# A change to a kernel

A Trainium2 kernel in raw Bass. Each change is traced through the code before it is run; then its result is given, and at the end why.

## The inputs

From the reference program:

~~~python
D_MODEL = 2048
BATCH = 1
SEQ = 256
DEPTH = 1
N_BRANCH = 4
BRANCH_WIDTH = D_MODEL // 4
LRU_WIDTH = BRANCH_WIDTH
LRU_BLOCKS = 8
LRU_BLOCK_DIM = LRU_WIDTH // LRU_BLOCKS
LRU_CONV = 4
LRU_C = 8.0
POOL_WIDTH = BRANCH_WIDTH
POOL_WINDOWS = (2, 4, 8, 16)
POOL_GROUPS = 4
POOL_GROUP_DIM = POOL_WIDTH // POOL_GROUPS
SCONV_WIDTH = BRANCH_WIDTH
SCONV_K = 3
ATTN_HEADS = 8
HEAD_DIM = BRANCH_WIDTH // ATTN_HEADS
ATTN_WIDTH = ATTN_HEADS * HEAD_DIM
Q_BLOCK = 128
D_FF = 4 * D_MODEL
EPS = 1e-6
IN_SIZES = (LRU_WIDTH, POOL_WIDTH, 3 * SCONV_WIDTH, 3 * ATTN_WIDTH, ATTN_HEADS, N_BRANCH * D_MODEL)
N_IN = sum(IN_SIZES)
HEAD_DIM_2 = 128
DIL_GROUPS = ((128, 1), (512, 4), (2048, 16))
HEADS_PER_DIL_GROUP = 4
N_HEADS_A = HEADS_PER_DIL_GROUP * len(DIL_GROUPS)
N_HEADS_B = 4
WIDTH_A = N_HEADS_A * HEAD_DIM_2
WIDTH_B = N_HEADS_B * HEAD_DIM_2
A_OUT = HEADS_PER_DIL_GROUP * HEAD_DIM_2
D_IN = 3 * WIDTH_A + 3 * WIDTH_B + 2 * D_MODEL
D_FF_2 = 5632
CONV_WIDTH = 3
def setup_inputs(seed=0):
    out = dict(first_inputs(seed))
    for name, value in second_inputs(seed + 1).items():
        if name != "x":
            out[name + "_2"] = value
    return out
def setup_inputs(seed=0):
    import zlib
    import numpy as np
    out = dict(_drawn_inputs(seed))
    spreads = {}
    factors = {'lru_br': 40.266, 'lru_bi': 28.859, 'q_norm_g': 4.137, 'k_norm_g': 4.253, 'conv_b_2': 8.0}
    for name, (base, spread) in spreads.items():
        noise = np.random.default_rng([zlib.crc32(name.encode()), seed]).standard_normal(out[name].shape)
        drawn = base * np.exp(spread * noise) if base else spread * noise
        out[name] = __import__('jax').numpy.asarray(drawn.astype(out[name].dtype))
    for name, factor in factors.items():
        out[name] = (out[name] * factor).astype(out[name].dtype)
    return out
~~~

## The kernel

This version passes the check below. Parts that the changes do not touch are left out, as marked.

~~~python
from contextlib import ExitStack
import numpy as np
import concourse.bass as bass
from concourse import mybir
F32 = mybir.dt.float32
F32R = mybir.dt.float32r
ACT = mybir.ActivationFunctionType
ALU = mybir.AluOpType
AX = mybir.AxisListType
P = 128
S = 256
D = 2048
KT = D // P
# ... lines 14 to 20 left out
HD = 64
# ... lines 22 to 42 left out
def constants():
# ... lines 44 to 46 left out
    ones = np.ones((P, P))
    common = np.concatenate([ident, ones], 1).astype(np.float32)
    same_head = (p // HD == f // HD)
# ... lines 50 to 52 left out
    first = np.concatenate([same_head, mask3, inv], 1).astype(np.float32)
# ... lines 54 to 59 left out
    before01 = np.concatenate([strict, np.ones((P, P))], 1)
    before_neg = np.where(before01 > 0, 0.0, NEG)
    later = (p > f)
    second = np.concatenate(groups + [before01, before_neg, later], 1).astype(np.float32)
# ... lines 64 to 163 left out
def build(nc, A, out):
# ... lines 165 to 168 left out
    with ExitStack() as ctx:
        def sb(name, shape, dt=F32):
            return ctx.enter_context(nc.sbuf_tensor(name, shape, dt))
        def sem(name):
            return ctx.enter_context(nc.semaphore(name))
        raw = sb("raw", [P, RING, 4 * S])
        wh = sb("w_high", [P, RING, 4 * S], F32R)
        wl = sb("w_low", [P, RING, 4 * S], F32R)
        act_a = sb("act_a", [P, KT, 2 * S], F32R)
        act_b = sb("act_b", [P, KT, 2 * S], F32R)
        G = sb("gates", [P, 32, S])
        PJ = sb("proj", [P, 34, S])
        par = sb("params", [P, NPAR])
        common = sb("common", [P, 2 * P])
        cbuf = sb("small_ops", [P, 2192])
        bcopy = sb("bcopy", [P, 2, 2, S])
        summ = sb("summ", [P, 2, 2, S])
        sqt = sb("sqt", [P, 2, 2, S])
        sqacc = sb("sqacc", [P, 2, S])
        rstd = sb("rstd", [P, S])
        rms_buf = sb("rms", [P, S])
        stat = sb("stat", [P, 84])
        wf_s = sb("w_f_split", [P, 2 * KT * HEADS], F32R)
        ps = ctx.enter_context(nc.psum_tensor("ps_gemm", [P, 2, 2, 2 * S], F32))
        pm = ctx.enter_context(nc.psum_tensor("ps_small", [P, 4, 2 * S], F32))
        ident, ones = common[:, 0:P], common[:, P:2 * P]
        wr_bd = cbuf[:, 0:512].rearrange("p (c n) -> p c n", c=4)
        wi_bd = cbuf[:, 512:1024].rearrange("p (c n) -> p c n", c=4)
        pool_w = cbuf[:, 1024:1536].rearrange("p (c n) -> p c n", c=4)
        w_f = cbuf[:, 1536:1664].rearrange("p (k n) -> p k n", k=KT)
        same_head = cbuf[:, 1664:1792]
        mask3 = cbuf[:, 1792:2176]
        inv16 = cbuf[:, 2176:2192]
        dist = cbuf[:, 0:768].rearrange("p (g n) -> p g n", g=GROUPS)
        before01 = cbuf[:, 768:1024]
# ... lines 204 to 209 stand in the diff
        resid = PJ[:, 0:KT, :]
        merged_m = PJ[:, KT:2 * KT, :]
        def pcol(name, i=0):
            c = COL[name]
            if isinstance(i, int):
                return par[:, c + i:c + i + 1]
            return par[:, bass.ds(i + c, 1)]
        MERGE_A = ["mix_a0", "mix_a1", "gates_a2", "mix_a2", "gates_a3"]
        MERGE_B = ["mix_b0", "gates_b1"]
        raw_full = [sem(f"raw_full{s}") for s in range(RING)]
        high_ready = sem("high_ready")
        split_done = sem("split_done")
        w_used = sem("w_used")
        b_copied = sem("b_copied")
        summed = sem("summed")
        epi_done = sem("epi_done")
        step = {k: sem(k) for k in ADDS}
# ... lines 227 to 229 left out
        in_par, in_common, in_c1, in_wf, in_c2, in_p, in_resid = (
            sem("in_" + n) for n in ("params", "common", "consts1", "w_f", "consts2", "p", "resid"))
        cum_out = sem("cum_out")
        in_cum = [sem(f"in_cum{b}") for b in range(2)]
        in_x = [sem(f"in_x{b}") for b in range(len(X_CHUNKS))]
        in_gain = sem("in_gain")
        in_half = [sem(f"in_half{n}") for n in range(4)]
        half_high, half_low, warmed = sem("half_high"), sem("half_low"), sem("warmed")
        stored = sem("stored")
        sq0_ready, sq0_added, hi0, lo0 = sem("sq0_ready"), sem("sq0_added"), sem("hi0"), sem("lo0")
        acc_reset, ssq_ready, rms_ready, rstd_ready = (
            sem("acc_reset"), sem("ssq_ready"), sem("rms_ready"), sem("rstd_ready"))
        act_chain, dve_chain, pool_chain = sem("act_chain"), sem("dve_chain"), sem("pool_chain")
        chain = {"act": 0, "dve": 0, "pool": 0}
        act_gate, pool_gate = sem("act_gate"), sem("pool_gate")
        zeroed, bd_zeroed = sem("zeroed"), sem("bd_zeroed")
        y_high, y_done = sem("y_high"), sem("y_done")
        wf_high, wf_low = sem("wf_high"), sem("wf_low")
        f_logits, f_biased, f_log, cum_ready, cumt_ps, cumt_ready = (
            sem(n) for n in ("f_logits", "f_biased", "f_log", "cum_ready", "cumt_ps", "cumt_ready"))
        nscale_ready, sp_exp = sem("nscale_ready"), sem("sp_exp")
        lru_base, lru_u, lru_ps, lru_act, lru_pre, lru_sqrt, lru_h = (
# ... lines 252 to 257 stand in the diff
            sem(n) for n in ("at_lg", "at_max", "at_exp", "at_ri", "at_p", "at_pt", "at_ptc", "at_o"))
        b_q, b_vps, b_v, b_lg, b_max, b_exp, b_ri, b_p, b_pt, b_ptc, b_o = (
            sem("b_" + n) for n in ("q", "vps", "v", "lg", "max", "exp", "ri", "p", "pt", "ptc", "o"))
        s_q, s_vps, s_v = sem("s_q"), sem("s_vps"), sem("s_v")
        s_z, s_abs, s_ln, s_lnb, s_suf, s_logw, s_w, s_o = (
            sem("s_" + n) for n in ("z", "abs", "ln", "lnb", "suf", "logw", "w", "o"))
        m_high, m_low = sem("m_high"), sem("m_low")
        sq_pair = sem("sq_pair")
        p_high, p_low, in_ple, ple_ps = sem("p_high"), sem("p_low"), sem("in_ple"), sem("ple_ps")
        pn_gain, pn_t, pn_r, pn_high, pn_low, pn_sq, pn_added = (
            sem("pn_" + n) for n in ("gain", "t", "r", "high", "low", "sq", "added"))
        def rows(w):
            return w.rearrange("(t p) n -> p t n", p=P)
        W = {k: rows(A[k]) for k in ("w_in", "w_branch", "w_out", "w_mlp_up", "w_mlp_down", "w_in_2",
                                     "w_branch_a_2", "w_branch_b_2", "w_out_2", "w_up_2", "w_down_2",
                                     "w_ple_in_2", "w_ple_gate_2")}
        x_v = rows(A["x_t"])
# ... lines 275 to 404 left out
        def take(stream, n=None):
            for _ in stream if n is None else range(n):
                if n is not None:
                    next(stream, None)
# ... lines 409 to 443 left out
        p_split = act_a[:, 6:8, :]
        ple_raw, ple_wh, ple_wl = flat(G[:, 16:24, :]), flat(act_a[:, 8:12, :]), flat(act_a[:, 12:16, :])
# ... lines 446 to 518 left out
        def _(pe):
# ... lines 520 to 522 left out
            def piece(ph, x_in, need, i, j, s, need_tile=None):
# ... lines 524 to 533 left out
                for k in range(4):
# ... lines 535 to 541 left out
                    def high_product(t):
                        o = k * S + t * P
                        if folded(ph, j):
                            nc.tensor.matmul(ps[:, g, t, 0:S], wh[:, at, o:o + P], high(x),
                                             start=first, stop=False, skip_group_check=True)
                            nc.tensor.matmul(ps[:, g, t, 0:S], wh[:, at, o:o + P], x[:, S:2 * S],
                                             start=False, stop=False, skip_group_check=True)
                        else:
                            nc.tensor.matmul(ps[:, g, t, :], wh[:, at, o:o + P], x,
                                             start=first, stop=False, skip_group_check=True)
                    def low_product(t):
                        o = k * S + t * P
                        return nc.tensor.matmul(ps[:, g, t, 0:S], wl[:, at, o:o + P], high(x),
                                                start=False, stop=final, skip_group_check=True)
# ... lines 556 to 585 left out
            def ssq(n, ready, value):
# ... lines 587 to 589 left out
                nc.tensor.matmul(pm[:, 3, 0:S], ones, sqacc[:, 0, :], start=True, stop=False)
                nc.tensor.matmul(pm[:, 3, 0:S], ones, sqacc[:, 1, :], start=False, stop=True).then_inc(ssq_ready, 1)
# ... lines 592 to 600 left out
            for j, s in steps(p0):
                piece(p0, from_buf(act_a), None, 0, j, s, need_x)
            def ssq_before(n, ph):
                pe.wait_ge(sq_added, after("sq_added", ph, 0, ph.U - 2) + 2)
                pe.wait_ge(rms_ready, n)
                nc.tensor.matmul(pm[:, 3, 0:S], ones, sqacc[:, 0, :], start=True, stop=False)
                nc.tensor.matmul(pm[:, 3, 0:S], ones, sqacc[:, 1, :], start=False, stop=False)
            def ssq_last(ph):
                g = bank(ph, ph.U - 1)
                pe.wait_ge(squared, after("squared", ph, 0, ph.U - 1))
                nc.tensor.matmul(pm[:, 3, 0:S], ones, sqt[:, g, 0, :], start=False, stop=False)
                nc.tensor.matmul(pm[:, 3, 0:S], ones, sqt[:, g, 1, :], start=False, stop=True).then_inc(ssq_ready, 1)
            def ple(ph):
                pe.wait_ge(p_low, 3 * (ph.half + 1))
                for u in range(2):
                    n, g = unit_no(ph, 0, u), bank(ph, u)
                    pe.wait_ge(summed, n + 1)
                    for t in range(4):
                        o = ps[:, g, t // 2, (t % 2) * S:(t % 2) * S + S]
                        for k in range(2):
                            c = k * 1024 + (4 * u + t) * P
                            x = p_split[:, k, :]
                            nc.tensor.matmul(o, ple_wh[:, c:c + P], high(x), start=(k == 0), stop=False,
                                             skip_group_check=True)
                            nc.tensor.matmul(o, ple_wh[:, c:c + P], x[:, S:2 * S], start=False, stop=False,
                                             skip_group_check=True)
                            last = nc.tensor.matmul(o, ple_wl[:, c:c + P], high(x), start=False, stop=(k == 1),
                                                    skip_group_check=True)
# ... lines 629 to 642 left out
            units(BY["proj_a"], from_buf(act_a))
            pe.wait_ge(wf_low, 1)
            for k in range(KT):
                c = 8 * HEADS * (k // 4) + HEADS * (k % 4)
                nc.tensor.matmul(pm[0:5 * HEADS, 0, 0:S], wf_s[:, c:c + 5 * HEADS], act_a[:, k, 0:S], start=(k == 0),
                                 stop=(k == KT - 1), skip_group_check=True)
                last = nc.tensor.matmul(pm[0:HEADS, 0, 0:S], wf_s[:, c:c + HEADS], act_a[:, k, S:2 * S], start=False,
                                        stop=(k == KT - 1), skip_group_check=True)
            last.then_inc(f_logits, 1)
            fill = straight([(BY["proj_b"], from_buf(act_a), None), (BY["gates_a0"], from_buf(act_a), None),
                             (BY["gates_a1"], from_buf(act_a), None)])
# ... lines 654 to 657 left out
                if c:
                    pe.wait_ge(lru_act, c)
                nc.tensor.matmul(pm[:, 1, 0:S], wr_bd[:, c, :], tile(G, 16), start=True, stop=True)
                nc.tensor.matmul(pm[:, 1, S:2 * S], wi_bd[:, c, :], tile(G, 16), start=True,
                                 stop=True).then_inc(lru_ps, 1)
                pe.wait_ge(pooled, c + 1)
                if c:
                    pe.wait_ge(pool_y, c)
                nc.tensor.matmul(pm[:, 2, 0:S], pool_w[:, c, :], tile(G, 25), start=True,
                                 stop=True).then_inc(pool_ps, 1)
                if c == 0:
                    pe.wait_ge(cum_ready, 1)
                    for q in range(2):
                        last = nc.tensor.transpose(pm[:, 0, 256 + 8 * q:264 + 8 * q],
                                                   PJ[0:HEADS, 32, q * P:q * P + P], ident[0:HEADS, 0:HEADS])
                    last.then_inc(cumt_ps, 1)
                take(fill, 3)
# ... lines 675 to 685 stand in the diff
                    pe.wait_ge(lru_act, BT)
                pe.wait_ge(epi_done, BY["proj_b"].unit0 + 2 + 5 + c // 2)
                for q in range(2):
                    last = nc.tensor.transpose(pm[:, 1, q * P:q * P + P], PJ[:, 28 + c, q * P:q * P + P], ident)
                last.then_inc(at_vps, 1)
                take(fill, 6)
                pe.wait_ge(at_qk, c + 1)
                pe.wait_ge(at_v, c + 1)
                if c:
                    pe.wait_ge(at_ptc, c)
                else:
                    pe.wait_ge(pool_y, BT)
                    pe.wait_ge(rms_ready, 1)
                heads = [slice(HD * e, HD * e + HD) for e in range(2)]
                for e in range(2):
                    nc.tensor.matmul(pm[:, 2 + e, 0:P], G[heads[e], 20, 0:P], G[heads[e], 21, 0:P], start=True,
                                     stop=True)
# ... lines 703 to 726 left out
            for q in range(4):
                if q > 1:
                    units(BY[f"gates_a{q}"], from_buf(act_a))
                def need_y(i, j, s):
                    pe.wait_ge(y_done, 16)
                units(BY[f"mix_a{q}"], lambda i, j, k: act_b[:, 4 * j + k, :], need_y)
# ... lines 733 to 747 left out
            units(BY["w_out"], from_buf(act_a), need_m)
            for g in range(4):
                if g == 0:
                    units(BY["mlp_up0"], from_buf(act_b), after_phase("w_out"),
                          lambda: ssq(1, sq_added, BY["w_out"].count0["sq_added"] + 8 + 2))
                else:
                    units(BY[f"mlp_up{g}"], from_buf(act_b))
                units(BY[f"mlp_down{g}"], from_buf(act_a), after_phase(f"mlp_up{g}"))
            units(BY["slots0"], from_buf(act_b), after_phase("mlp_down3"),
                  lambda: ssq(2, sq_added, BY["mlp_down3"].count0["sq_added"] + 8 + 2))
            units(BY["slots0_end"], from_buf(act_b))
            pe.wait_ge(in_c2, 16)
            fill = straight([(BY[x], from_buf(act_b), None) for x in ("slots1", "slots1_end", "stick", "gates_b0")])
# ... lines 761 to 793 left out
                    for q in range(2):
                        nb = GROUPS * (q + 1)
                        for b in range(nb):
                            g, kt = b // (q + 1), b % (q + 1)
                            last = nc.tensor.matmul(pm[:, 3, q * P:q * P + P], PJ[:, 30 + g, kt * P:kt * P + P],
                                                    probs_t(q)[:, g, kt * P:kt * P + P],
                                                    start=(b == 0), stop=(b == nb - 1))
                    last.then_inc(b_o, 1)
            take(fill, 3)
            for h in range(SLOTS):
                pe.wait_ge(y_high, 20 + h)
                pe.wait_ge(epi_done, BY["stick"].unit0 + 5 + h // 2 + 2)
                pe.wait_ge(s_q, h + 1)
                nc.tensor.matmul(pm[:, 0, 0:S], G[:, 4 + h, 0:P], PJ[:, 20, :], start=True, stop=True)
                nc.tensor.matmul(pm[:, 0, S:S + P], G[:, 4 + h, P:S], PJ[:, 20, P:S], start=True,
                                 stop=True).then_inc(s_z, 1)
                for q in range(2):
# ... lines 811 to 822 stand in the diff
                pe.wait_ge(s_w, h + 1)
                nc.tensor.matmul(pm[:, 2, 0:S], PJ[:, 21, 0:P], PJ[:, 26, :], start=True, stop=False,
                                 skip_group_check=True)
                nc.tensor.matmul(pm[:, 2, P:S], PJ[:, 21, P:S], PJ[:, 27, 0:P], start=False, stop=True,
                                 skip_group_check=True).then_inc(s_o, 1)
                take(fill, 3)
            take(fill)
            for half in range(2):
                if half:
                    units(BY["gates_b1"], from_buf(act_b))
                def need_y2(i, j, s):
                    pe.wait_ge(y_done, 24 if j % 2 else 20)
                units(BY[f"mix_b{half}"], lambda i, j, k: act_a[:, 4 * (j % 2) + k, :], need_y2)
            def need_m2(i, j, s):
                if s < 2:
                    pe.wait_ge(m_low, 12 + 4 * (s + 1))
                else:
                    pe.wait_ge(epi_done, BY["mix_b1"].unit0 + 8 + 2)
            two_units(BY["w_out2_0"], act_b, None, need_m2)
            units(BY["w_out2"], from_buf(act_b))
            units(BY["w_out2_end"], from_buf(act_b))
# ... lines 844 to 848 left out
            def ssq_h():
                pe.wait_ge(pn_added, 1)
                pe.wait_ge(rms_ready, 4)
                for c in range(4):
                    last = nc.tensor.matmul(pm[:, 3, 0:S], ones, G[:, 16 + c, :], start=(c == 0), stop=(c == 3))
                last.then_inc(ssq_ready, 1)
            for g in range(3):
                if g == 0:
                    two_units(BY["ffn_up0_0"], act_a, need_pn(0))
                    units(BY["ffn_up0"], from_buf(act_a), None, ssq_h, None, (0, 2))
                else:
                    units(BY[f"ffn_up{g}"], from_buf(act_a))
                if g == 2:
                    two_units(BY["ffn_down2"], act_b, None, after_phase("ffn_up2"))
                else:
                    units(BY[f"ffn_down{g}"], from_buf(act_b), after_phase(f"ffn_up{g}"))
            units(BY["ffn_down2_end"], from_buf(act_b))
            gap(5, BY["ffn_down2_end"], BY["ple1"], 2)
            two_units(BY["ple_gate_0"], act_a, need_pn(16))
            units(BY["ple_gate"], from_buf(act_a))
            units(BY["ple_gate_end"], from_buf(act_a))
        @block.scalar
        def _(act):
            def link(ins):
                chain["act"] += 1
                ins.then_inc(act_chain, 1)
                act.wait_ge(act_chain, chain["act"])
            def piece(ph, i, j, s):
# ... lines 877 to 881 left out
                nc.scalar.copy(wh[:, at, :], raw[:, at, :]).then_inc(high_ready, 1)
# ... lines 883 to 887 left out
            def copy_half(ph, i, j):
# ... lines 889 to 891 left out
                nc.scalar.copy(bcopy[:, g], ps[:, g, :, S:2 * S]).then_inc(b_copied, 1)
            def epilogue(ph, i, j, copied=False):
# ... lines 894 to 918 left out
                elif k == "resid":
# ... lines 920 to 922 left out
                    for t in range(2):
                        last = nc.scalar.activation(tile(act_b, t0 + t)[:, 0:S], tile(PJ, t0 + t), ACT.Copy,
# ... lines 925 to 927 left out
                elif k == "up":
                    act.wait_ge(acted, after("acted", ph, i, j))
                    apart()
                    nc.scalar.copy(tiles(act_a, t0, 2)[:, :, 0:S], summ[:, g]).then_inc(high_out, 1)
# ... lines 932 to 942 left out
            def stages(ph, i, j):
                k, g, n = ph.kind, bank(ph, j), unit_no(ph, i, j)
                t0 = dst_tile(ph, i, j)
                def high_merged(i, j):
                    buf, t = act_a if k == "branch4s" else act_b, dst_tile(ph, i, j)
                    act.wait_ge(merged, after("merged", ph, i, j))
                    apart()
                    nc.scalar.copy(tiles(buf, t, 2)[:, :, 0:S], tiles(PJ, t + 16, 2)).then_inc(high_out, 1)
# ... lines 951 to 970 left out
                def end():
# ... lines 972 to 975 left out
                    else:
                        apart()
                        nc.scalar.copy(tiles(act_b, t0, 2)[:, :, 0:S], G[:, 30:32, :]).then_inc(high_out, 1)
                return [lambda: epilogue(ph, i, j), base, lambda: None, end]
            def square(src, g, value):
                act.wait_ge(sq_added, value)
                apart()
                nc.scalar.activation(sqt[:, g], src, ACT.Square).then_inc(squared, 1)
# ... lines 984 to 1000 left out
            nc.scalar.preload_act_table(ACT.Square)
            p0, pa = BY["proj_0"], BY["proj_a"]
            def first_half(j, s):
                at = slot(p0, j, s)
                act.wait_ge(in_half[2 * s + j], 16)
                nc.scalar.copy(wh[:, at, 0:2 * S], raw[:, at, 0:2 * S]).then_inc(half_high, 1)
            def second_half(j, s):
                at = slot(p0, j, s)
                act.wait_ge(raw_full[at], 16)
                nc.scalar.copy(wh[:, at, 2 * S:4 * S], raw[:, at, 2 * S:4 * S]).then_inc(high_ready, 1)
            for s in range(4):
# ... lines 1012 to 1017 left out
                for k in range(4 * s, 4 * s + 4):
# ... lines 1019 to 1022 left out
                    nc.scalar.activation(act_a[:, k, 0:S], G[:, k, :], ACT.Copy,
# ... lines 1024 to 1029 left out
                nc.scalar.activation(tiles(G, 16 + 4 * s, 4), tiles(G, 4 * s, 4), ACT.Square).then_inc(sq0_ready, 1)
# ... lines 1031 to 1040 left out
            nc.scalar.copy(wf_high_part, w_f4).then_inc(wf_high, 1)
# ... lines 1042 to 1045 left out
            link(nc.scalar.activation(stat[:, 0:4], lam, ACT.Abs))
            link(nc.scalar.activation(stat[:, 4:8], stat[:, 0:4], ACT.Exp, scale=-1.0))
# ... lines 1048 to 1053 left out
            link(nc.scalar.activation(G[0:HEADS, 30, :], PJ[0:HEADS, 32, :], ACT.Abs))
            link(nc.scalar.activation(G[0:HEADS, 30, :], G[0:HEADS, 30, :], ACT.Exp, scale=-1.0))
            nc.scalar.activation(G[0:HEADS, 30, :], G[0:HEADS, 30, :], ACT.Ln, bias=1.0).then_inc(f_log, 1)
            act.wait_ge(nscale_ready, 1)
            for c in range(BT):
# ... lines 1059 to 1069 left out
                act.wait_ge(lru_act, c + 1)
                nc.scalar.activation(tile(G, 19), tile(G, 17), ACT.Exp, scale=stat[:, 12 + c:13 + c])
                nc.scalar.activation(tile(G, 20), tile(G, 17), ACT.Tanh,
                                     scale=stat[:, 12 + c:13 + c]).then_inc(lru_pre, 1)
                act.wait_ge(pool_ps, c + 1)
                nc.scalar.activation(tile(G, 26), pm[:, 2, 0:S], ACT.Copy,
                                     scale=pcol("pool_scale", c)).then_inc(pool_y, 1)
                take(fill, 2)
                nc.scalar.preload_act_table(ACT.Sqrt)
                act.wait_ge(lru_sqrt, 2 * c + 1)
                nc.scalar.activation(tile(G, 21), tile(G, 21), ACT.Sqrt).then_inc(lru_sqrt, 1)
                take(fill, 2)
                act.wait_ge(lru_h, c + 1)
                nc.scalar.copy(act_b[:, c, 0:S], tile(G, 22)).then_inc(y_high, 1)
                act.wait_ge(pool_y, c + 1)
                nc.scalar.copy(act_b[:, 4 + c, 0:S], tile(G, 26)).then_inc(y_high, 1)
                act.wait_ge(sc_y, c + 1)
# ... lines 1087 to 1094 stand in the diff
                if c:
                    act.wait_ge(at_qk, c)
                nc.scalar.activation(G[:, 18:20, :].rearrange("p o n -> p (o n)"), pm[:, 0, :], ACT.Sqrt,
                                     scale=1.0 / HD, bias=eps_t).then_inc(at_rms, 1)
                take(fill, 7)
                nc.scalar.preload_act_table(ACT.Exp)
                act.wait_ge(at_max, c + 1)
                sv = flat3(G, 26)
                for e in range(2):
                    nc.scalar.activation(sv[:, e, 0:P], sv[:, e, 0:P], ACT.Exp, bias=stat[:, 36 + e:37 + e],
                                         accum_out=stat[:, 40 + e:41 + e])
                    last = nc.scalar.activation(sv[:, e, P:3 * P], sv[:, e, P:3 * P], ACT.Exp,
                                                bias=stat[:, 38 + e:39 + e], accum_out=stat[:, 42 + e:43 + e])
                last.then_inc(at_exp, 1)
                act.wait_ge(at_ri, c + 1)
                for e in range(2):
                    nc.scalar.activation(sv[:, e, 0:P], sv[:, e, 0:P], ACT.Copy, scale=stat[:, 60 + e:61 + e])
# ... lines 1112 to 1116 left out
                link(nc.scalar.copy(G[:, 23, :], pm[:, 0, 0:S]))
                nc.scalar.copy(act_b[:, 12 + c, 0:S], G[:, 23, :]).then_inc(y_high, 1)
# ... lines 1119 to 1130 left out
            def early_high(last_gates, buf, n):
                gates = BY[last_gates]
                act.wait_ge(w_used, end_piece(gates, gates.bodies - 1, gates.U - 1))
                for t in range(n):
                    nc.scalar.copy(buf[:, t, 0:S], PJ[:, 16 + t, :]).then_inc(m_high, 1)
# ... lines 1136 to 1142 left out
            early = early_high("gates_a3", act_a, 12)
# ... lines 1144 to 1160 left out
            for half in range(2):
                f = ((7, 11), (5, 6))[half]
                for e in range(2):
                    h = 2 * half + e
                    take(fill, f[0])
                    act.wait_ge(b_max, h + 1)
                    nc.scalar.activation(probs(0), probs(0), ACT.Exp, bias=stat[:, 36:37], accum_out=stat[:, 38:39])
                    nc.scalar.activation(probs(1), probs(1), ACT.Exp, bias=stat[:, 37:38],
                                         accum_out=stat[:, 39:40]).then_inc(b_exp, 1)
                    act.wait_ge(b_ri, h + 1)
                    nc.scalar.activation(probs(0), probs(0), ACT.Copy, scale=stat[:, 40:41])
                    nc.scalar.activation(probs(1), probs(1), ACT.Copy, scale=stat[:, 41:42]).then_inc(b_p, 1)
                    take(fill, f[1])
                    act.wait_ge(b_o, h + 1)
                    link(nc.scalar.copy(PJ[:, 25, :], pm[:, 3, 0:S]))
                    nc.scalar.copy(act_a[:, h, 0:S], PJ[:, 25, :]).then_inc(y_high, 1)
            take(fill, 2)
            for h in range(SLOTS):
                nc.scalar.preload_act_table_set("natural_log_exp_and_others")
                act.wait_ge(s_abs, h + 1)
                z3, l3, w3 = zview(PJ, 24), zview(PJ, 22), zview(PJ, 26)
# ... lines 1182 to 1187 stand in the diff
                take(fill, 2)
                act.wait_ge(s_o, h + 1)
                act.wait_ge(y_done, 20 + h)
                link(nc.scalar.copy(PJ[:, 28, :], pm[:, 2, 0:S]))
                nc.scalar.copy(act_a[:, 4 + h, 0:S], PJ[:, 28, :]).then_inc(y_high, 1)
                take(fill, 3)
            take(fill)
            pend = phases(MERGE_B, ended.pop(), LEAD)
            early = early_high("gates_b1", act_b, 8)
            pend = one(pend, BY["mix_b1"], False, lambda: take(early, 2), first_of(BY["w_out2_0"]))
            def ple_high(half, before):
                act.wait_ge(in_p, 16)
                act.wait_ge(w_used, end_piece(before, before.bodies - 1, before.U - 1))
                nc.scalar.copy(p_split[:, :, 0:S], PJ[:, 32:34, :]).then_inc(p_high, 1)
                yield
                act.wait_ge(in_ple, 16 * (half + 1))
                for c in (0, 1024):
                    nc.scalar.copy(ple_wh[:, c:c + 1024], ple_raw[:, c:c + 1024]).then_inc(p_high, 1)
                    yield
            def ple_out(ph, u):
# ... lines 1208 to 1210 left out
                nc.scalar.copy(flat(G[:, t0:t0 + 4, :]),
# ... lines 1212 to 1215 left out
            def high_x(half, gain, k, n=1):
                act.wait_ge(pn_r, 16 * half + k + n)
                if gain:
                    for t in range(k, k + n):
                        nc.scalar.activation(act_a[:, t, 0:S], PJ[:, t, :], ACT.Copy,
                                             scale=pcol(gain, t)).then_inc(pn_high, 1)
                else:
                    nc.scalar.copy(act_a[:, k:k + n, 0:S], PJ[:, k:k + n, :]).then_inc(pn_high, n)
            def squares(t):
                nc.scalar.activation(G[:, 16 + t:20 + t, :], PJ[:, t:t + 4, :], ACT.Square).then_inc(pn_sq, 1)
# ... lines 1226 to 1378 left out
        def _(dve):
            def link(ins):
                chain["dve"] += 1
                ins.then_inc(dve_chain, 1)
                dve.wait_ge(dve_chain, chain["dve"])
            def piece(ph, i, j, s):
                n, at = piece_no(ph, i, j, s), slot(ph, j, s)
                dve.wait_ge(high_ready, n + 1)
                nc.vector.tensor_tensor(wl[:, at, :], raw[:, at, :], wh[:, at, :].bitcast(F32),
                                        ALU.subtract).then_inc(split_done, 1)
# ... lines 1389 to 1391 left out
            def low(dst, src, inc):
                nc.vector.tensor_tensor(dst[:, :, S:2 * S], src, dst[:, :, 0:S].bitcast(F32), ALU.subtract).then_inc(inc, 1)
# ... lines 1394 to 1408 left out
            def epilogue(ph, i, j):
# ... lines 1410 to 1458 left out
                if k == "resid":
# ... lines 1460 to 1462 left out
                    for t in range(2):
                        d = tile(act_b, t0 + t)
                        last = nc.vector.scalar_tensor_tensor(out=d[:, S:2 * S], in0=tile(PJ, t0 + t),
                                                              scalar=pcol(gain, t0 + t), in1=d[:, 0:S].bitcast(F32),
                                                              op0=ALU.mult, op1=ALU.subtract)
                    last.then_inc(epi_done, 1)
                elif k == "up":
# ... lines 1470 to 1474 left out
                    low(tiles(act_a, t0, 2), s2, epi_done)
# ... lines 1476 to 1478 left out
            def stages(ph, i, j):
# ... lines 1480 to 1534 left out
                def rest():
                    if j:
                        dve.wait_ge(high_out, after("high_out", ph, i, j))
                        low(tiles(act_b, t0, 2), G[:, 30:32, :], epi_done)
# ... lines 1539 to 1546 left out
            def merged_low(ph, i, j):
                dve.wait_ge(high_out, after("high_out", ph, i, j))
                low(tiles(act_a if ph.kind == "branch4s" else act_b, dst_tile(ph, i, j), 2),
# ... lines 1550 to 1563 left out
            def first_half(j, s):
                at = slot(p0, j, s)
                dve.wait_ge(half_high, 2 * s + j + 1)
                nc.vector.tensor_tensor(wl[:, at, 0:2 * S], raw[:, at, 0:2 * S], wh[:, at, 0:2 * S].bitcast(F32),
                                        ALU.subtract).then_inc(half_low, 1)
            def second_half(j, s):
                at = slot(p0, j, s)
                dve.wait_ge(high_ready, 2 * s + j + 1)
                nc.vector.tensor_tensor(wl[:, at, 2 * S:4 * S], raw[:, at, 2 * S:4 * S],
                                        wh[:, at, 2 * S:4 * S].bitcast(F32), ALU.subtract).then_inc(split_done, 1)
            for s in range(4):
# ... lines 1575 to 1580 left out
                for k in range(4 * s, 4 * s + 4):
# ... lines 1582 to 1584 left out
                    nc.vector.scalar_tensor_tensor(out=act_a[:, k, S:2 * S], in0=G[:, k, :],
                                                   scalar=pcol("g_mix", k), in1=act_a[:, k, 0:S].bitcast(F32),
                                                   op0=ALU.mult, op1=ALU.subtract).then_inc(lo0, 1)
# ... lines 1588 to 1612 left out
            nc.vector.tensor_tensor(wf_low_part, w_f4, wf_high_part.bitcast(F32), ALU.subtract).then_inc(wf_low, 1)
# ... lines 1614 to 1618 left out
            link(nc.vector.memset(onesrow, 1.0))
            lam = par[:, COL["lru_lambda"]:COL["lru_lambda"] + 4]
            link(nc.vector.tensor_scalar(stat[:, 16:20], lam, -1.0, 0.0, ALU.mult, ALU.max))
            dve.wait_ge(sp_exp, 1)
            link(nc.vector.tensor_tensor(stat[:, 16:20], stat[:, 16:20], stat[:, 8:12], ALU.add))
            nc.vector.tensor_scalar(stat[:, 12:16], stat[:, 16:20], -8.0, None, ALU.mult)
            nc.vector.tensor_scalar(stat[:, 20:21], pcol("q_g"), HD ** -0.5, None, ALU.mult).then_inc(nscale_ready, 1)
            dve.wait_ge(f_logits, 1)
            f_part = G[0:HEADS, 31, :]
            link(nc.vector.tensor_copy(f_part, pm[4 * HEADS:5 * HEADS, 0, 0:S]))
            link(nc.vector.tensor_tensor(f_part, pm[0:HEADS, 0, 0:S], f_part, ALU.add))
            link(nc.vector.tensor_tensor(PJ[0:HEADS, 32, :], f_part, rstd[0:HEADS, :], ALU.mult))
            nc.vector.tensor_scalar(PJ[0:HEADS, 32, :], PJ[0:HEADS, 32, :], par[0:HEADS, COL["forget_b"]:COL["forget_b"] + 1],
                                    None, ALU.add).then_inc(f_biased, 1)
            for c in range(BT):
# ... lines 1634 to 1636 left out
                link(nc.vector.tensor_tensor(tile(G, 27), PJ[:, 12 + c, :], PJ[:, 16 + c, :], ALU.mult))
# ... lines 1638 to 1651 left out
                link(nc.vector.scalar_tensor_tensor(out=pw, in0=src, scalar=1.0 / win, in1=xp, op0=ALU.mult,
                                                    op1=ALU.subtract))
                link(nc.vector.tensor_tensor(stat[:, 44:44 + win], src[:, 0:win], inv16[:, 0:win], ALU.mult))
                nc.vector.tensor_tensor(pw[:, 0:win], stat[:, 44:44 + win], xp[:, 0:win],
                                        ALU.subtract).then_inc(pooled, 1)
                if c == 0:
                    dve.wait_ge(f_log, 1)
                    link(nc.vector.scalar_tensor_tensor(out=G[0:HEADS, 31, :], in0=PJ[0:HEADS, 32, :], scalar=0.0,
                                                        in1=G[0:HEADS, 30, :], op0=ALU.min, op1=ALU.subtract))
                    link(nc.vector.tensor_tensor_scan(PJ[0:HEADS, 32, :], G[0:HEADS, 12, :], G[0:HEADS, 31, :], 0.0,
# ... lines 1662 to 1667 left out
                for tap in (1, 0):
                    sh = 2 - tap
                    link(nc.vector.scalar_tensor_tensor(out=y[:, sh:S], in0=z[:, 0:S - sh],
# ... lines 1671 to 1676 left out
                link(nc.vector.tensor_tensor(v, tile(G, 19), tile(G, 19), ALU.mult))
                link(nc.vector.scalar_tensor_tensor(out=v, in0=v, scalar=1.0, in1=tile(G, 20), op0=ALU.add,
                                                    op1=ALU.mult))
                nc.vector.tensor_scalar(v, v, -1.0, TINY, ALU.mult, ALU.max).then_inc(lru_sqrt, 1)
                link(nc.vector.tensor_tensor(tile(G, 18), tile(G, 18), u, ALU.mult))
                take(fill, 1)
                dve.wait_ge(lru_sqrt, 2 * c + 2)
                link(nc.vector.tensor_tensor(v, v, tile(G, 18), ALU.mult))
                nc.vector.tensor_tensor_scan(tile(G, 22), tile(G, 19), v, 0.0, ALU.mult,
                                             ALU.add).then_inc(lru_h, 1)
                take(fill, 2)
                if c == 0:
                    dve.wait_ge(cumt_ps, 1)
                    nc.vector.tensor_copy(stat[:, 66:82], pm[:, 0, 256:272]).then_inc(cumt_ready, 1)
                for b, src in ((0, 22), (1, 26), (2, 28)):
                    dve.wait_ge(y_high, 3 * c + b + 1)
                    low(act_b[:, 4 * b + c:4 * b + c + 1, :], G[:, src:src + 1, :], y_done)
# ... lines 1694 to 1700 stand in the diff
                rr = G[:, 18:20, :].rearrange("p o n -> p (o n)")
                link(nc.vector.reciprocal(rr, rr))
                nc.vector.scalar_tensor_tensor(out=G[:, 20, :], in0=PJ[:, 20 + c, :], scalar=stat[:, 20:21],
                                               in1=G[:, 18, :], op0=ALU.mult, op1=ALU.mult)
                nc.vector.scalar_tensor_tensor(out=G[:, 21, :], in0=PJ[:, 24 + c, :], scalar=pcol("k_g"),
                                               in1=G[:, 19, :], op0=ALU.mult, op1=ALU.mult).then_inc(at_qk, 1)
                take(fill, 2)
                mn, sv, pt = flat3(G, 23), flat3(G, 26), flat3(G, 29)
                dve.wait_ge(in_cum[c % 2], 2 * 16 * (c // 2 + 1))
                for e in range(2):
                    row = PJ[:, 16 + 2 * (c % 2) + e, :]
                    nc.vector.tensor_tensor(mn[:, e, 0:P], row[:, 0:P], mask3[:, 0:P], ALU.add)
                    last = nc.vector.tensor_tensor(mn[:, e, P:3 * P], row, mask3[:, P:3 * P], ALU.add)
                link(last)
                take(fill, 4)
                dve.wait_ge(at_lg, c + 1)
                for e in range(2):
# ... lines 1718 to 1724 left out
                link(last)
                nc.vector.reduce_max(stat[:, 32:34], sv[:, :, 0:P], AX.X)
                link(nc.vector.reduce_max(stat[:, 34:36], sv[:, :, P:3 * P], AX.X))
# ... lines 1728 to 1736 left out
                low(act_b[:, 12 + c:13 + c, :], G[:, 23:24, :], y_done)
# ... lines 1738 to 1740 left out
            early = early_low(act_a, 0, 12)
# ... lines 1742 to 1755 left out
            dve.wait_ge(in_c2, 16)
# ... lines 1757 to 1760 left out
            for half in range(2):
                f = ((4, 3, 7, 4), (3, 2, 4, 2))[half]
                dve.wait_ge(epi_done, BY[f"slots{half}_end"].unit0 + 1 + 2)
                for e in range(2):
# ... lines 1765 to 1782 left out
                    link(last)
                    nc.vector.tensor_reduce(stat[:, 32:33], probs(0), AX.XY, ALU.max)
                    link(nc.vector.tensor_reduce(stat[:, 33:34], probs(1), AX.XY, ALU.max))
# ... lines 1786 to 1796 left out
                    low(act_a[:, h:h + 1, :], PJ[:, 25:26, :], y_done)
            dve.wait_ge(epi_done, BY["stick"].unit0 + 2 + 2)
            def scale_q(h):
                dve.wait_ge(y_done, 20 + h)
                nc.vector.tensor_scalar(PJ[:, 20, :], G[:, h, :], HD2_SCALE, None, ALU.mult).then_inc(s_q, 1)
            scale_q(0)
            take(fill, 2)
            for h in range(SLOTS):
                dve.wait_ge(s_z, h + 1)
                nc.vector.tensor_copy(zview(PJ, 24), pm[:, 0, 0:3 * P]).then_inc(s_abs, 1)
                dve.wait_ge(s_vps, h + 1)
                nc.vector.tensor_copy(PJ[:, 21, :], pm[:, 2, 0:S]).then_inc(s_v, 1)
                dve.wait_ge(s_lnb, h + 1)
                z3, l3, w3 = zview(PJ, 24), zview(PJ, 22), zview(PJ, 26)
                link(nc.vector.scalar_tensor_tensor(out=l3, in0=z3, scalar=0.0, in1=l3, op0=ALU.max, op1=ALU.add))
                nc.vector.scalar_tensor_tensor(out=l3[:, 0:S], in0=l3[:, 0:S], scalar=-1.0, in1=before01,
                                               op0=ALU.mult, op1=ALU.mult)
                nc.vector.scalar_tensor_tensor(out=l3[:, S:3 * P], in0=l3[:, S:3 * P], scalar=-1.0,
                                               in1=before01[:, 0:P], op0=ALU.mult, op1=ALU.mult).then_inc(s_ln, 1)
                dve.wait_ge(s_ln, h + 1)
# ... lines 1817 to 1822 stand in the diff
                take(fill, 3)
                dve.wait_ge(y_high, 20 + h + 1)
                low(act_a[:, 4 + h:5 + h, :], PJ[:, 28:29, :], y_done)
                if h + 1 < SLOTS:
                    scale_q(h + 1)
                take(fill, 3)
            take(fill)
            pend = phases(MERGE_B, ended.pop(), LEAD)
            early = early_low(act_b, 12, 8)
            pend = one(pend, BY["mix_b1"], False, None, first_of(BY["w_out2_0"]))
            def ple_low(half):
                dve.wait_ge(p_high, 3 * half + 1)
                low(p_split, PJ[:, 32:34, :], p_low)
                yield
                for c in range(2):
                    at = slice(1024 * c, 1024 * c + 1024)
                    dve.wait_ge(p_high, 3 * half + c + 2)
                    nc.vector.tensor_tensor(ple_wl[:, at], ple_raw[:, at], ple_wh[:, at].bitcast(F32),
                                            ALU.subtract).then_inc(p_low, 1)
# ... lines 1842 to 1849 left out
            def low_x(half, gain, k, n=1):
                dve.wait_ge(pn_high, 16 * half + k + n)
                if gain:
                    for t in range(k, k + n):
                        nc.vector.scalar_tensor_tensor(
                            out=act_a[:, t, S:2 * S], in0=PJ[:, t, :], scalar=pcol(gain, t),
                            in1=act_a[:, t, 0:S].bitcast(F32), op0=ALU.mult, op1=ALU.subtract).then_inc(pn_low, 1)
                else:
                    nc.vector.tensor_tensor(act_a[:, k:k + n, S:2 * S], PJ[:, k:k + n, :],
                                            act_a[:, k:k + n, 0:S].bitcast(F32), ALU.subtract).then_inc(pn_low, n)
# ... lines 1860 to 2022 left out
        def _(pool):
            def link(ins):
                chain["pool"] += 1
                ins.then_inc(pool_chain, 1)
                pool.wait_ge(pool_chain, chain["pool"])
# ... lines 2028 to 2119 left out
            for c in range(BT):
# ... lines 2121 to 2123 left out
                for m in range(c + 1):
# ... lines 2125 to 2127 left out
                    link(nc.gpsimd.tensor_tensor(dst[:, sh:S], src[:, sh:S], src[:, 0:S - sh], ALU.add))
# ... lines 2129 to 2142 left out
            pool.dma_start(cbuf[:, 0:1408], A["second"]).then_inc(in_c2, 16)
# ... lines 2144 to 2211 left out
~~~

## The check

Each version is built for the chip and then run in the instruction-level simulator with its race detector on. The run must end, and the outputs must be finite and agree with the reference within bounds. A version can fail by a data race, a semaphore race, a deadlock, NaN or inf, wrong values, a read of memory that it has not written, or a refusal by the build. The simulator fills memory that was never written with NaN and refuses most reads of bytes that still belong to an earlier tile.

## Change 1, to the kernel above

~~~diff
--- before.py
+++ after.py
@@ -204,6 +204,9 @@
         before_neg = cbuf[:, 1024:1280]
         later = cbuf[:, 1280:1408]
         onesrow = G[:, 12, :]
+        zo_head, zo_ones, zo_later = wf_s[:, 0:P], wf_s[:, 0:P], wf_s[:, P:2 * P]
+        sq_high, sq_low = act_b[:, 15, :], act_b[:, 14, :]
+        l_high, l_low = act_a[:, 12, 0:3 * P], act_a[:, 13, 0:3 * P]
         wf_parts = wf_s[:].rearrange("p (q a n) -> p a q n", q=4, a=2)
         wf_high_part, wf_low_part = wf_parts[:, 0], wf_parts[:, 1]
         w_f4 = w_f.rearrange("p (q r) n -> p q (r n)", q=4)
@@ -252,6 +255,7 @@
             sem(n) for n in ("lru_base", "lru_u", "lru_ps", "lru_act", "lru_pre", "lru_sqrt", "lru_h"))
         win_ready, pooled, pool_ps, pool_y = (sem(n) for n in ("win_ready", "pooled", "pool_ps", "pool_y"))
         sc_z, sc_base, sc_y = sem("sc_z"), sem("sc_base"), sem("sc_y")
+        at_low, s_high, s_low, zero_one = sem("at_low"), sem("s_high"), sem("s_low"), sem("zero_one")
         at_sq, at_ssq, at_rms, at_qk, at_vps, at_v = (
             sem(n) for n in ("at_sq", "at_ssq", "at_rms", "at_qk", "at_vps", "at_v"))
         at_lg, at_max, at_exp, at_ri, at_p, at_pt, at_ptc, at_o = (
@@ -675,11 +679,20 @@
             pe.wait_ge(cumt_ready, 1)
             for c in range(BT):
                 take(fill, 2)
-                pe.wait_ge(at_sq, c + 1)
+                if c == 0:
+                    pe.wait_ge(zero_one, 1)
+                if c < 3:
+                    pe.wait_ge(at_low, c + 1)
+                else:
+                    pe.wait_ge(at_sq, c + 1)
                 if c:
                     pe.wait_ge(y_high, 12 + c)
-                nc.tensor.matmul(pm[:, 0, :], same_head, G[:, 16:18, :].rearrange("p o n -> p (o n)"),
-                                 start=True, stop=True).then_inc(at_ssq, 1)
+                if c < 3:
+                    nc.tensor.matmul(pm[:, 0, :], zo_head, sq_high, start=True, stop=False)
+                    nc.tensor.matmul(pm[:, 0, :], zo_head, sq_low, start=False, stop=True).then_inc(at_ssq, 1)
+                else:
+                    nc.tensor.matmul(pm[:, 0, :], same_head, G[:, 16:18, :].rearrange("p o n -> p (o n)"),
+                                     start=True, stop=True).then_inc(at_ssq, 1)
                 if c:
                     pe.wait_ge(at_max, c)
                 else:
@@ -811,12 +824,20 @@
                     last = nc.tensor.transpose(pm[:, 2, q * P:q * P + P], G[:, 8 + h, q * P:q * P + P], ident)
                 last.then_inc(s_vps, 1)
                 take(fill, 3)
-                pe.wait_ge(s_ln, h + 1)
-                nc.tensor.matmul(pm[:, 1, 0:S], later, PJ[:, 22, :], start=True, stop=False,
+                if h == 0:
+                    pe.wait_ge(zero_one, 2)
+                pe.wait_ge(s_low, h + 1)
+                nc.tensor.matmul(pm[:, 1, 0:S], zo_later, l_high[:, 0:S], start=True, stop=False,
                                  skip_group_check=True)
-                nc.tensor.matmul(pm[:, 1, P:S], ones, PJ[:, 23, 0:P], start=False, stop=True,
+                nc.tensor.matmul(pm[:, 1, 0:S], zo_later, l_low[:, 0:S], start=False, stop=False,
                                  skip_group_check=True)
-                nc.tensor.matmul(pm[:, 1, S:S + P], later, PJ[:, 23, 0:P], start=True, stop=True,
+                nc.tensor.matmul(pm[:, 1, P:S], zo_ones, l_high[:, S:3 * P], start=False, stop=False,
+                                 skip_group_check=True)
+                nc.tensor.matmul(pm[:, 1, P:S], zo_ones, l_low[:, S:3 * P], start=False, stop=True,
+                                 skip_group_check=True)
+                nc.tensor.matmul(pm[:, 1, S:S + P], zo_later, l_high[:, S:3 * P], start=True, stop=False,
+                                 skip_group_check=True)
+                nc.tensor.matmul(pm[:, 1, S:S + P], zo_later, l_low[:, S:3 * P], start=False, stop=True,
                                  skip_group_check=True).then_inc(s_suf, 1)
                 take(fill, 2)
                 pe.wait_ge(s_v, h + 1)
@@ -1087,8 +1108,15 @@
                 nc.scalar.copy(act_b[:, 8 + c, 0:S], tile(G, 28)).then_inc(y_high, 1)
             for c in range(BT):
                 act.wait_ge(epi_done, BY["proj_b"].unit0 + 2 + 3 + c // 2)
+                if c == 0:
+                    act.wait_ge(f_logits, 1)
+                    nc.scalar.copy(zo_head, same_head).then_inc(zero_one, 1)
                 nc.scalar.activation(G[:, 16, :], PJ[:, 20 + c, :], ACT.Square)
-                nc.scalar.activation(G[:, 17, :], PJ[:, 24 + c, :], ACT.Square).then_inc(at_sq, 1)
+                if c < 3:
+                    link(nc.scalar.activation(G[:, 17, :], PJ[:, 24 + c, :], ACT.Square))
+                    nc.scalar.copy(sq_high, G[:, 16:18, :].rearrange("p o n -> p (o n)")).then_inc(at_sq, 1)
+                else:
+                    nc.scalar.activation(G[:, 17, :], PJ[:, 24 + c, :], ACT.Square).then_inc(at_sq, 1)
                 take(fill, 2)
                 nc.scalar.preload_act_table(ACT.Sqrt)
                 act.wait_ge(at_ssq, c + 1)
@@ -1182,6 +1210,12 @@
                 link(nc.scalar.activation(l3, z3, ACT.Abs))
                 link(nc.scalar.activation(l3, l3, ACT.Exp, scale=-1.0))
                 nc.scalar.activation(l3, l3, ACT.Ln, bias=1.0).then_inc(s_lnb, 1)
+                if h == 0:
+                    act.wait_ge(in_c2, 16)
+                    nc.scalar.copy(zo_ones, ones)
+                    nc.scalar.copy(zo_later, later).then_inc(zero_one, 1)
+                act.wait_ge(s_ln, h + 1)
+                nc.scalar.copy(l_high, l3).then_inc(s_high, 1)
                 take(fill, 3)
                 act.wait_ge(s_logw, h + 1)
                 nc.scalar.activation(w3, w3, ACT.Exp).then_inc(s_w, 1)
@@ -1694,7 +1728,12 @@
             dve.wait_ge(cumt_ready, 1)
             for c in range(BT):
                 dve.wait_ge(y_done, 12 + c)
-                take(fill, 2)
+                take(fill, 1)
+                if c < 3:
+                    dve.wait_ge(at_sq, c + 1)
+                    nc.vector.tensor_tensor(sq_low, G[:, 16:18, :].rearrange("p o n -> p (o n)"),
+                                            sq_high.bitcast(F32), ALU.subtract).then_inc(at_low, 1)
+                take(fill, 1)
                 dve.wait_ge(at_vps, c + 1)
                 nc.vector.tensor_copy(G[:, 22, :], pm[:, 1, 0:S]).then_inc(at_v, 1)
                 dve.wait_ge(at_rms, c + 1)
@@ -1817,6 +1856,8 @@
                 link(nc.vector.tensor_tensor(z3, z3, l3, ALU.add))
                 nc.vector.tensor_tensor(z3[:, 0:S], z3[:, 0:S], before_neg, ALU.add)
                 link(nc.vector.tensor_tensor(z3[:, S:3 * P], z3[:, S:3 * P], before_neg[:, 0:P], ALU.add))
+                dve.wait_ge(s_high, h + 1)
+                nc.vector.tensor_tensor(l_low, l3, l_high.bitcast(F32), ALU.subtract).then_inc(s_low, 1)
                 take(fill, 2)
                 dve.wait_ge(s_suf, h + 1)
                 nc.vector.tensor_tensor(w3, z3, pm[:, 1, 0:3 * P], ALU.add).then_inc(s_logw, 1)
~~~

### Trace

**Step 1. Inventory.**
- Names: `zo_head` and `zo_ones` are both `wf_s[:, 0:P]`, and `zo_later` is `wf_s[:, P:2 * P]`. `sq_high` and `sq_low` are tiles 15 and 14 of `act_b`. `l_high` and `l_low` are 384 columns of tiles 12 and 13 of `act_a`.
- Semaphores added: `at_low`, `s_high`, `s_low`, `zero_one`.
- PE attention: for c<3 the sum over squares in bank `pm[:, 0, :]` becomes two F32R matmuls, behind `at_low`.
- PE stick: three fp32 matmuls into `pm[:, 1]` become six F32R ones, behind `s_low` and `zero_one` 2.
- ACT attention: copies `same_head` to `zo_head` and writes `sq_high` before `at_sq`.
- ACT stick: copies `ones`, `later` and `l_high`, with new waits on `in_c2` and `s_ln`.
- DVE attention: writes `sq_low` between two fills.
- DVE stick: writes `l_low` before its fill.

**Step 2. Sizes and operands.** `w_f` spans 128 columns over KT=16, so HEADS is 8, which agrees with partitions 32:40 in `pm[4 * HEADS:5 * HEADS`. `wf_s` is then 2·16·8 = 256 columns, exactly two 128-column halves. `sq_high` is 512 wide and matches the flattened `G[:, 16:18, :]`. `l_high[:, S:3 * P]` is 128 wide and matches `pm[:, 1, P:S]`. Both matmul operands are F32R and are written by ACT or DVE instructions with F32R outputs, the form that `wh` and `wl` use. No SBUF is allocated.

**Step 3. Does `zo_head` overwrite weights still in use?** The forget-gate matmuls read `wf_s` and end with `last.then_inc(f_logits, 1)`. The Trainium skill's TensorE page says that matmuls complete in program order, so the last increment covers all of them. ACT's `act.wait_ge(f_logits, 1)` closes it. The second half, written later as `zo_later`, has the same reader.

Is `same_head` loaded from ACT's view? Its constants share one array with `inv`. DVE uses `inv16` before `pooled`, PE waits `pooled`, and ACT waits `pool_ps` in the earlier loop. That chain carries the load to ACT, given DVE's own load wait, which is left out.

**Step 4. Attention squares, by trips.**
c=0: ACT squares into G16 and G17. `link` waits for the second before the copy reads both, and ACT is FIFO. `at_sq` becomes 1, DVE subtracts, `at_low` becomes 1, and PE runs both matmuls; `at_ssq` becomes 1 on the second.
c=1: before ACT rewrites G16 and `sq_high` it has passed `act.wait_ge(at_ssq, c + 1)` of c=0. That follows PE's reads, and through `at_low` DVE's reads. DVE rewrites `sq_low` after `at_sq` 2, which is also past PE's read.
c=2 repeats this. c=3: PE waits `at_sq` 4, incremented by the else branch, and reads G directly. Counts agree.

**Step 5. Do tiles 14 and 15 collide with the attention outputs?** `act_b[:, 12 + c, 0:S]` puts tile 14 at the end of c=2 and tile 15 at the end of c=3. Tile 14's last scratch read is PE at c=2, before `at_ssq` 3, which ACT waited for. DVE writes the low half of tile 14 after that. Tile 15's scratch ends at c=2 as well. This is why c=3 keeps the old path. The consumer `need_y` waits for `y_done` 16, so no mixing matmul reads scratch. PE's fill here is `proj_b` and two gate phases from `act_a`.

**Step 6. Can the new DVE wait deadlock?** DVE now stops at `at_sq` after one fill, not two. ACT reaches `at_sq` on `epi_done` ≥ unit0+5 (c=0), while PE's `at_vps` needs unit0+7. The old code already needed unit0+7 with DVE held after two fills, so unit0+5 must come by then. It needs two units fewer, and one fill step would have to finish more than two units to matter. At c=2 the pair is unit0+6 and unit0+8, the same gap.
ACT increments `at_sq` before its own two fills, so DVE's second fill is reachable whether or not ACT waits for it. PE's `at_low` adds a dependence on DVE's first fill, which might want PE work behind it. The fill bodies are left out, so this stays unproved but not contradicted.

**Step 7. Stick constants.** `zo_ones` overwrites `zo_head`, whose last PE use preceded `at_ssq` 3, long waited by ACT. `later` is guarded by `act.wait_ge(in_c2, 16)`. `ones` was read by PE for sums that ACT's later work depends on. `zero_one` goes to 1 in attention and 2 here, both from ACT in order, so PE's two waits each have one meaning.

**Step 8. Stick order and ring of waits.** For h=0 ACT gives `s_lnb`, then waits `s_ln` before its fill. DVE between `s_abs` and `s_ln` takes no fill; it needs `s_vps`, and PE's transposes follow `s_z` with only `for q in range(2):` between. So `s_ln` needs nothing behind ACT's wait. ACT writes `l_high`, DVE passes `s_high`, writes `l_low` and raises `s_low`; PE then multiplies and raises `s_suf`. No cycle appears.

For h=1: ACT rewrites `l3` after `s_abs` 2, which DVE issues after its `l_low` subtraction and after `s_suf` 1. `l_high` is rewritten after `s_ln` 2, past PE's reads. `l_low` is rewritten by DVE past `s_suf`. The last trip is alike.

**Step 9. Does anything else hold `act_a` tiles 12 and 13?** The phases in PE's fill read `act_b`, attention outputs use tiles 0 to 7, and the `mlp_down3` reads precede the stick matmuls on PE. `ple_wl` covers 12 to 15, but `ple_low` stands after the loop on DVE, behind `s_suf`. These accesses are ordered as printed.

**Step 10. PSUM accumulation and values.** In bank 1 the first matmul starts and clears the bank. The next three accumulate on set bits in 0:256 and 128:256. The fifth, on 256:384, starts again: the PSUM page says this clears the bits of the bank and leaves the data, and no later matmul adds to 0:256. The sixth accumulates only onto 256:384, whose bits the fifth set. The result is right: later·l plus ones·l for the next key tile, as before.
DVE reads the bank after `s_suf` on the sixth. Its previous read precedes its `s_low`, so the next write is ordered. The 0/1 matrices are exact in F32R, and high plus low keeps the sums near fp32.

**Step 11. Weighing.** No printed line gives a fault. The riskiest new access is the reuse of `act_b` tiles 14 and 15, closed by `at_ssq` and by the `c < 3` split. The remaining doubt is DVE's wait between the fills, whose bodies are not shown. The forecast is a pass.

Verdict before the run: it passes the check (chance of passing: 82 in 100).

### Result

The version passed the check. It also gave the right result on a Trainium2 chip.

## Why change 1 passed

A near version was refused by the build:

~~~text
AssertionError: ran out of SBUF while allocating tensor square_parts (dt.float32r[128, 2, 512]); need 4096B, have 992B (base=228352, top=229344)
  line 2240, in kernel: build(nc, A, out)
  line 192, in build: sq_parts = sb("square_parts", [P, 2, 2 * S], F32R)
  line 171, in sb: return ctx.enter_context(nc.sbuf_tensor(name, shape, dt))
~~~

From that version to this one:

~~~diff
--- before.py
+++ after.py
@@ -190,5 +190,4 @@
         stat = sb("stat", [P, 84])
         wf_s = sb("w_f_split", [P, 2 * KT * HEADS], F32R)
-        sq_parts = sb("square_parts", [P, 2, 2 * S], F32R)
         ps = ctx.enter_context(nc.psum_tensor("ps_gemm", [P, 2, 2, 2 * S], F32))
         pm = ctx.enter_context(nc.psum_tensor("ps_small", [P, 4, 2 * S], F32))
@@ -207,6 +206,6 @@
         onesrow = G[:, 12, :]
         zo_head, zo_ones, zo_later = wf_s[:, 0:P], wf_s[:, 0:P], wf_s[:, P:2 * P]
-        sq_high, sq_low = sq_parts[:, 0], sq_parts[:, 1]
-        l_high, l_low = sq_high[:, 0:3 * P], sq_low[:, 0:3 * P]
+        sq_high, sq_low = act_b[:, 15, :], act_b[:, 14, :]
+        l_high, l_low = act_a[:, 12, 0:3 * P], act_a[:, 13, 0:3 * P]
         wf_parts = wf_s[:].rearrange("p (q a n) -> p a q n", q=4, a=2)
         wf_high_part, wf_low_part = wf_parts[:, 0], wf_parts[:, 1]
@@ -683,9 +682,16 @@
                 if c == 0:
                     pe.wait_ge(zero_one, 1)
-                pe.wait_ge(at_low, c + 1)
+                if c < 3:
+                    pe.wait_ge(at_low, c + 1)
+                else:
+                    pe.wait_ge(at_sq, c + 1)
                 if c:
                     pe.wait_ge(y_high, 12 + c)
-                nc.tensor.matmul(pm[:, 0, :], zo_head, sq_high, start=True, stop=False)
-                nc.tensor.matmul(pm[:, 0, :], zo_head, sq_low, start=False, stop=True).then_inc(at_ssq, 1)
+                if c < 3:
+                    nc.tensor.matmul(pm[:, 0, :], zo_head, sq_high, start=True, stop=False)
+                    nc.tensor.matmul(pm[:, 0, :], zo_head, sq_low, start=False, stop=True).then_inc(at_ssq, 1)
+                else:
+                    nc.tensor.matmul(pm[:, 0, :], same_head, G[:, 16:18, :].rearrange("p o n -> p (o n)"),
+                                     start=True, stop=True).then_inc(at_ssq, 1)
                 if c:
                     pe.wait_ge(at_max, c)
@@ -1107,6 +1113,9 @@
                     nc.scalar.copy(zo_head, same_head).then_inc(zero_one, 1)
                 nc.scalar.activation(G[:, 16, :], PJ[:, 20 + c, :], ACT.Square)
-                link(nc.scalar.activation(G[:, 17, :], PJ[:, 24 + c, :], ACT.Square))
-                nc.scalar.copy(sq_high, G[:, 16:18, :].rearrange("p o n -> p (o n)")).then_inc(at_sq, 1)
+                if c < 3:
+                    link(nc.scalar.activation(G[:, 17, :], PJ[:, 24 + c, :], ACT.Square))
+                    nc.scalar.copy(sq_high, G[:, 16:18, :].rearrange("p o n -> p (o n)")).then_inc(at_sq, 1)
+                else:
+                    nc.scalar.activation(G[:, 17, :], PJ[:, 24 + c, :], ACT.Square).then_inc(at_sq, 1)
                 take(fill, 2)
                 nc.scalar.preload_act_table(ACT.Sqrt)
@@ -1721,7 +1730,8 @@
                 dve.wait_ge(y_done, 12 + c)
                 take(fill, 1)
-                dve.wait_ge(at_sq, c + 1)
-                nc.vector.tensor_tensor(sq_low, G[:, 16:18, :].rearrange("p o n -> p (o n)"), sq_high.bitcast(F32),
-                                        ALU.subtract).then_inc(at_low, 1)
+                if c < 3:
+                    dve.wait_ge(at_sq, c + 1)
+                    nc.vector.tensor_tensor(sq_low, G[:, 16:18, :].rearrange("p o n -> p (o n)"),
+                                            sq_high.bitcast(F32), ALU.subtract).then_inc(at_low, 1)
                 take(fill, 1)
                 dve.wait_ge(at_vps, c + 1)
~~~

Space decides it first. The near version added `sq_parts = sb("square_parts", [P, 2, 2 * S], F32R)`. That is 2·512·4 = 4096 B per partition, and the message says 992 B were left, so it was 3104 B short and the build stopped.

This version drops that line and takes scratch from buffers already allocated: `sq_high, sq_low = act_b[:, 15, :], act_b[:, 14, :]`, and `l_high`, `l_low` in `act_a` tiles 12 and 13.

Borrowing brings a lifetime risk. `act_b[:, 12 + c, 0:S]` stores attention outputs, so tile 14 holds one from the end of c=2. A split at c=3 would overwrite it. The `c < 3` branches send c=3 to the fp32 `same_head` matmul, behind `at_sq`. Before that, ACT writes tile 14 only after `act.wait_ge(at_ssq, c + 1)`, which the second of the two matmuls raises, so the scratch has been read.

In the stick loop DVE raises `s_ln` for the next trip only after `s_suf`, which protects `l_high`; its own `s_suf` wait protects `l_low`.

The capacity rule comes from the message, the lifetimes from the code. A version that borrows the tiles without the c=3 branch was not run.

The trace in hindsight. Step 2's "No SBUF is allocated" meets the fault of the near version, and step 5 decides the rest: tiles 14 and 15 are free until the ends of c=2 and c=3. Step 11 names that pair as the riskiest access.

The recounts hold: 256 columns in `wf_s`, unit0+5 against unit0+7 at c=0, unit0+6 against unit0+8 at c=2, and six matmuls with two starts in bank 1.

Step 6 rested on left-out fill bodies and left a deadlock open; the run ended, so that doubt is settled. Step 3 assumed DVE's left-out wait for the constants; the race detector reported nothing there. The correct chip run also fits step 10's accumulation order.

To carry over. When a change splits operands into high and low parts in a kernel with nearly full SBUF, count the bytes of any new buffer. If it borrows existing tiles instead, find the trip at which each tile receives its real contents and check that scratch use ends before it.
